# A change to a kernel

A Trainium2 kernel in raw Bass. Each change is traced through the code before it is run; then its result is given, and at the end why.

## The inputs

From the reference program:

~~~python
D_MODEL = 1024
BATCH = 1
SEQ = 256
DEPTH = 2
CHUNK = 64
Q_BLOCK = 128
EPS = 1e-6
N_EVEN = (DEPTH + 1) // 2
N_ODD = DEPTH // 2
A_HEADS = 8
A_NOPE = 64
A_ROPE = 32
A_V = 64
A_Q_LORA = 256
A_KV_LORA = 128
A_THETA = 10000.0
B_HEADS = 8
B_DH = 64
B_LEFT_CHUNKS = 8
B_BAND = B_LEFT_CHUNKS + 1
B_REL_CLIP = 128
EVEN_IN = A_Q_LORA + A_KV_LORA + A_ROPE + 3 * B_HEADS * B_DH
EVEN_MIX = A_HEADS * A_V + B_HEADS * B_DH
C_HEADS = 8
C_DH = 64
C_ROPE = C_DH // 4
ROPE_THETA = 500000.0
C_MIX = C_HEADS * 2 * C_DH
FF_DENSE = 2752
N_EXPERTS = 8
TOP_K = 2
FF_EXPERT = 3584
kernel_name = 'hybrid_mla_band_diffattn_moe_trunk'
_drawn_inputs = setup_inputs
def setup_inputs(seed: int = 0) -> dict:
    key = jax.random.key(seed)
    ks = iter(jax.random.split(key, 40))
    nrm = lambda shape, scale: jax.random.normal(next(ks), shape, jnp.float32) * scale
    gain = lambda shape: 1.0 + nrm(shape, 0.1)
    d = D_MODEL
    x = nrm((BATCH, SEQ, d), 1.0)
    positions = (jax.random.randint(next(ks), (BATCH, 1), 0, 8192, dtype=jnp.int32)
                 + jnp.arange(SEQ, dtype=jnp.int32)[None, :])
    return {
        'x': x,
        'positions': positions,
        'ev_norm_mix': gain((N_EVEN, d)),
        'ev_w_in': nrm((N_EVEN, d, EVEN_IN), d ** -0.5),
        'ev_g_cq': gain((N_EVEN, A_Q_LORA)),
        'ev_g_ckv': gain((N_EVEN, A_KV_LORA)),
        'ev_w_uq': nrm((N_EVEN, A_Q_LORA, A_HEADS, A_NOPE + A_ROPE), A_Q_LORA ** -0.5),
        'ev_w_ukv': nrm((N_EVEN, A_KV_LORA, A_HEADS, A_NOPE + A_V), A_KV_LORA ** -0.5),
        'ev_a_qnorm': gain((N_EVEN, A_NOPE + A_ROPE)),
        'ev_a_knorm': gain((N_EVEN, A_NOPE + A_ROPE)),
        'ev_b_qnorm': gain((N_EVEN, B_DH)),
        'ev_b_knorm': gain((N_EVEN, B_DH)),
        'ev_b_rel_bias': nrm((N_EVEN, B_HEADS, 2 * B_REL_CLIP + 1), 0.5),
        'ev_w_out': nrm((N_EVEN, EVEN_MIX, d), EVEN_MIX ** -0.5),
        'ev_norm_ff': gain((N_EVEN, d)),
        'ev_ff_gate': nrm((N_EVEN, d, FF_DENSE), d ** -0.5),
        'ev_ff_up': nrm((N_EVEN, d, FF_DENSE), d ** -0.5),
        'ev_ff_down': nrm((N_EVEN, FF_DENSE, d), FF_DENSE ** -0.5),
        'od_norm_mix': gain((N_ODD, d)),
        'od_w_qkv': nrm((N_ODD, d, 3 * C_MIX), d ** -0.5),
        'od_c_qnorm': gain((N_ODD, C_DH)),
        'od_c_knorm': gain((N_ODD, C_DH)),
        'od_lam_q1': nrm((N_ODD, C_DH), 0.1),
        'od_lam_k1': nrm((N_ODD, C_DH), 0.1),
        'od_lam_q2': nrm((N_ODD, C_DH), 0.1),
        'od_lam_k2': nrm((N_ODD, C_DH), 0.1),
        'od_c_subnorm': gain((N_ODD, 2 * C_DH)),
        'od_w_out': nrm((N_ODD, C_MIX, d), C_MIX ** -0.5),
        'od_norm_ff': gain((N_ODD, d)),
        'od_router': nrm((N_ODD, d, N_EXPERTS), d ** -0.5),
        'od_ex_gate': nrm((N_ODD, N_EXPERTS, d, FF_EXPERT), d ** -0.5),
        'od_ex_up': nrm((N_ODD, N_EXPERTS, d, FF_EXPERT), d ** -0.5),
        'od_ex_down': nrm((N_ODD, N_EXPERTS, FF_EXPERT, d), FF_EXPERT ** -0.5),
    }
def setup_inputs(seed=0):
    import zlib
    import numpy as np
    out = dict(_drawn_inputs(seed))
    spreads = {}
    factors = {'od_lam_k1': 8.0, 'od_lam_k2': 6.587}
    for name, (base, spread) in spreads.items():
        noise = np.random.default_rng([zlib.crc32(name.encode()), seed]).standard_normal(out[name].shape)
        drawn = base * np.exp(spread * noise) if base else spread * noise
        out[name] = __import__('jax').numpy.asarray(drawn.astype(out[name].dtype))
    for name, factor in factors.items():
        out[name] = (out[name] * factor).astype(out[name].dtype)
    return out
~~~

## The kernel

This version passes the check below. Parts that the changes do not touch are left out, as marked.

~~~python
import math
from contextlib import ExitStack
import numpy as np
import concourse.bass as bass
from concourse import mybir
F32 = mybir.dt.float32
F32R = mybir.dt.float32r
I32 = mybir.dt.int32
ALU = mybir.AluOpType
ACT = mybir.ActivationFunctionType
AX = mybir.AxisListType
P = 128
D = 1024
T = 256
TT = T // P
DC = D // P
# ... lines 17 to 19 left out
A_HEADS, A_NOPE, A_ROPE, A_V, A_QL, A_KVL = 8, 64, 32, 64, 256, 128
A_QK = A_NOPE + A_ROPE
B_HEADS, B_DH, B_CLIP = 8, 64, 128
EVEN_IN = A_QL + A_KVL + A_ROPE + 3 * B_HEADS * B_DH
O_CKV = A_QL
O_KR = O_CKV + A_KVL
O_BQ = O_KR + A_ROPE
O_BK = O_BQ + B_HEADS * B_DH
O_BV = O_BK + B_HEADS * B_DH
C_HEADS, C_DH, C_ROPE = 8, 64, 16
C_MIX = C_HEADS * 2 * C_DH
# ... lines 31 to 34 left out
N = 512
# ... lines 36 to 38 left out
FCH = -(-FF // N)
# ... lines 40 to 48 left out
G_AQ, G_AK, G_BQ, G_BK, G_CQ, G_CK, G_SUB = 35, 36, 37, 38, 39, 40, 41
G_ROWS = 42
# ... lines 51 to 83 left out
STREAM = weight_stream()
DENSE = len(STREAM)
EXPERT = expert_stream()
AT = {item: n for n, item in enumerate(STREAM)}
# ... lines 88 to 113 left out
def trunk(nc, w, out):
    with ExitStack() as ctx:
# ... lines 116 to 118 left out
        def sem(name):
            return ctx.enter_context(nc.semaphore(name))
# ... lines 121 to 124 left out
        xT_hi = sb("xT_hi", [P, DC, T], F32R)
        xT_lo = sb("xT_lo", [P, DC, T], F32R)
        hT_hi = sb("hT_hi", [P, 4, T], F32R)
        hT_lo = sb("hT_lo", [P, 4, T], F32R)
        xs = sb("xs", [P, TT, D])
        ident = sb("ident", [P, P])
# ... lines 131 to 138 left out
        gcol = sb("gcol", [P, G_ROWS])
# ... lines 140 to 156 left out
        psum_l = sb("psum_l", [P, 2 * C_HEADS, TT])
        rinv = sb("rinv", [P, 2 * C_HEADS, TT])
# ... lines 159 to 166 left out
        with ExitStack() as dense_stage:
            work = dense_stage.enter_context(nc.sbuf_tensor("work", [P, WORK], F32))
# ... lines 169 to 189 left out
        u0 = carve(work, 0, TT, EVEN_IN)
        qa = carve(work, 3904, TT, A_HEADS * A_QK)
        kva = carve(work, 5440, TT, A_HEADS * (A_NOPE + A_V))
        ka = carve(work, 7488, TT, A_HEADS * A_QK)
        bias = carve(work, 9024, B_HEADS, T)
        S0 = 7
        s0 = carve(work, 11072, S0, 384)
        qta, kta = carve(tail, 0, A_HEADS, T), carve(tail, 2048, A_HEADS, T)
        qtb, ktb = carve(tail, 4096, B_HEADS // 2, T), carve(tail, 5120, B_HEADS // 2, T)
        pt0 = carve(work, 7488, 2, 384)
# ... lines 200 to 213 left out
        u1 = carve(work, 0, TT, 3 * C_MIX)
# ... lines 215 to 219 left out
        pt1 = carve(work, C_MIX, 2, 384)
# ... lines 221 to 223 left out
        ps = ctx.enter_context(nc.psum_tensor("ps", [P, 8, N], F32))
# ... lines 225 to 240 left out
        unit_used = sem("unit_used")
# ... lines 242 to 289 left out
        max_ready = sem("max_ready")
        exp_done = sem("exp_done")
        diff_done = sem("diff_done")
        p_psum = sem("p_psum")
        p_turned = sem("p_turned")
        p_turned_mla = sem("p_turned_mla")
# ... lines 296 to 301 stand in the diff
        router_ready = sem("router_ready")
        h_ready = sem("h_ready")
        lam_sums = sem("lam_sums")
# ... lines 305 to 335 left out
        y_hi_ready = sem("y_hi_ready")
        y_lo_ready = sem("y_lo_ready")
        y_psum = sem("y_psum")
        scatter_psum = sem("scatter_psum")
# ... lines 340 to 346 stand in the diff
            return slice(j % 2 * P, (j % 2 + 1) * P)
# ... lines 348 to 357 stand in the diff
        assert FF - (FCH - 1) * N <= 2 * P
        n_gains = 16
        n_rows = 9
        IN_J = -(-EVEN_IN // N)
        QKV_J = 3 * C_MIX // N
        def cols(j, total):
# ... lines 364 to 369 stand in the diff
        def gains(first, n, width):
            return gcol[:, first:first + n].unsqueeze(2).to_broadcast([P, n, width])
# ... lines 372 to 375 left out
        def _(sp):
            for t in range(TT):
                sp.dma_start(h[:, t, :], w["x"][0, t * P:(t + 1) * P, :]).then_inc(x_landed[t], 16)
            def other_gains():
                sp.wait_ge(gain_ones, 1)
                for first, name in ((G_FF0, "ev_norm_ff"), (G_MIX1, "od_norm_mix"), (G_FF1, "od_norm_ff")):
                    sp.dma_start(gain_rows[first:first + DC, :], w[name][0].rearrange("(k p) -> k p", p=P)).then_inc(gains_landed, 16)
                sp.dma_start(gain_rows[G_C:G_C + 2, :], w["ev_g_cq"][0].rearrange("(k p) -> k p", p=P)).then_inc(gains_landed, 16)
                sp.dma_start(gain_rows[G_C + 2:G_C + 3, :], w["ev_g_ckv"]).then_inc(gains_landed, 16)
                sp.dma_start(gain_rows[G_SUB:G_SUB + 1, :], w["od_c_subnorm"]).then_inc(gains_landed, 16)
# ... lines 386 to 476 left out
        def _(act):
            chain = [0]
            def link(ins):
                chain[0] += 1
                ins.then_inc(act_chain, 1)
                act.wait_ge(act_chain, chain[0])
# ... lines 483 to 494 left out
            def split_to(end):
                for n in range(done[0], min(end, DENSE)):
                    if n == 0:
                        act.wait_ge(first_landed, 16)
                        act.activation(w_hi[:, 0, 0:UNIT // 2], raw[:, 0, 0:UNIT // 2], ACT.Copy).then_inc(first_hi, 1)
                        act.wait_ge(landed[0], 16)
                        act.activation(w_hi[:, 0, UNIT // 2:UNIT], raw[:, 0, UNIT // 2:UNIT], ACT.Copy).then_inc(hi_ready, 1)
                        continue
                    act.wait_ge(landed[raw_of(n)], 16 * landings(n))
                    if n >= SPLIT:
                        act.wait_ge(unit_used, n - SPLIT + 1)
                    for r, a, m in pieces(n):
                        ins = act.activation(w_hi[0:r, n % SPLIT, a:a + m], raw[0:r, raw_of(n), a:a + m], ACT.Copy)
                    ins.then_inc(hi_ready, 1)
                done[0] = max(done[0], end)
# ... lines 510 to 525 left out
            def norm_roots(k):
                act.wait_ge(act_chain, chain[0])
                act.activation(root[:, 2 * k:2 * k + TT], ssq[:, 2 * k:2 * k + TT], ACT.Sqrt,
                               scale=1.0 / D, bias=eps[:, 0:1]).then_inc(root_ready, 1)
            def project(kind, layer, u, total, chunks):
                for j in chunks:
# ... lines 532 to 534 left out
                    if j == 0:
                        act.wait_ge(rstd_ready, 2 * layer + 1)
                    act.wait_ge(unit_used, n + 1)
                    act.activation(u[:, 0, a:a + m], ps[:, 4 + 2 * (j % 2), 0:m], ACT.Copy,
                                   scale=rstd[:, 4 * layer:4 * layer + 1]).then_inc(proj_act[layer], 1)
            def turn_q(f, dst, rows, col):
                act.wait_ge(qk_psum, f + 1)
                act.activation(dst, blocks(f % 4)[0:rows], ACT.Copy, scale=gcol[0:rows, col:col + 1]).then_inc(q_turned, 1)
            def exponentials(u, unit, s, slot):
                act.wait_ge(max_ready, unit + 1)
                act.activation(s[:, slot, 0:P], s[:, slot, 0:P], ACT.Exp, scale=-1.0,
                               bias=negmax[:, u, 0:1], accum_out=psum_l[:, u, 0:1])
                act.activation(s[:, slot, P:384], s[:, slot, P:384], ACT.Exp, scale=-1.0,
                               bias=negmax[:, u, 1:2], accum_out=psum_l[:, u, 1:2]).then_inc(exp_done, 1)
            def turn_p(head, pt):
# ... lines 550 to 563 stand in the diff
            norm_part(0, 1)
            split_to(1)
            norm_part(0, 2)
# ... lines 567 to 600 left out
            act.activation(rs[:, 32:48], ss[:, 32:48], ACT.Sqrt, scale=1.0 / A_ROPE, bias=eps[:, 0:1]).then_inc(a_roots, 1)
# ... lines 602 to 604 left out
            act.activation(sq_b, u0[:, :, O_BQ:O_BV], ACT.Square).then_inc(u_squared, 1)
            act.wait_ge(u_sums, 2)
            act.activation(rs[:, 48:80], ss[:, 48:80], ACT.Sqrt, scale=1.0 / B_DH, bias=eps[:, 0:1]).then_inc(u_roots, 1)
# ... lines 608 to 610 left out
                    turn_q(4 * t + 2 * half, qta[0:A_QK, 4 * half:4 * half + 4, t * P:(t + 1) * P], A_QK, G_AQ)
            for t in range(TT):
                turn_q(8 + 2 * t, qtb[:, :, t * P:(t + 1) * P], P, G_BQ)
# ... lines 614 to 628 stand in the diff
            norm_square(1, 0)
            norm_part(6, 1)
            norm_square(1, 1)
# ... lines 632 to 635 left out
            for j in range(FCH + 1):
                for t in range(TT):
                    if j < FCH:
                        split_to(AT["gate", j, t] + SPLIT + 1)
                    if j >= 1:
                        m = cols(j - 1, FF)[1]
                        whole, s = m // P, TT * (j - 1) + t
                        bank = LAST_BANK if j == FCH and t == 1 else 3
# ... lines 644 to 668 left out
            for m in range(2):
# ... lines 670 to 675 left out
                act.activation(part_groups(rs, m), part_groups(ss, m), ACT.Sqrt, scale=1.0 / C_DH, bias=eps[:, 0:1]).then_inc(u_roots, 1)
            project("qkv", 1, u1, 3 * C_MIX, range(4, QKV_J))
            for t in range(TT):
# ... lines 679 to 685 stand in the diff
                act.activation(half_heads(rs, half), half_heads(ss, half), ACT.Sqrt, scale=1.0 / (2 * C_DH), bias=eps[:, 0:1]).then_inc(o_roots, 1)
            for i in range(C_HEADS + TURN_LAG):
                if i < C_HEADS:
                    for m in range(2):
                        exponentials(2 * i + m, A_HEADS + B_HEADS + 2 * i + m, s1, (2 * i + m) % S1)
                if i == C_HEADS:
                    load_root_table()
                if i == C_HEADS + 1:
                    square_outputs(0)
# ... lines 695 to 704 stand in the diff
                act.wait_ge(landed[r], i * (16 * len(EXPERT) // RAW) + 16 * (DENSE_LANDINGS[r] + q // RAW + 1))
                act.wait_ge(unit_used, i * len(EXPERT) + DENSE + q - SPLIT + 1)
                act.activation(w_hi[:, (DENSE + q) % SPLIT, :], raw[:, r, :], ACT.Copy).then_inc(hi_ready, 1)
            def gathered_hi(p, half):
                act.wait_ge(gather_psum, 4 * p + 2 * half + 1)
                bank = GATHER_BANK[2 * half]
                act.activation(xT_hi[:, 4 * half:4 * half + 4, :], ps[:, bank:bank + 2, :].rearrange("p b (c n) -> p (b c) n", n=T),
                               ACT.Copy).then_inc(x_hi_ready, 1)
            def gathered_lo(p, half):
                act.wait_ge(gather_psum, 4 * p + 2 * half + 2)
                bank = GATHER_BANK[2 * half + 1]
                act.activation(xT_lo[:, 4 * half:4 * half + 4, :], ps[:, bank:bank + 2, :].rearrange("p b (c n) -> p (b c) n", n=T),
                               ACT.Copy).then_inc(x_lo_ready, 1)
# ... lines 718 to 729 left out
            def expert(i, even, p, begun, gathers):
                first = i * len(EXPERT) + DENSE
# ... lines 732 to 812 left out
        def _(dve):
            chain = [0]
            def link(ins):
                chain[0] += 1
                ins.then_inc(vec_chain, 1)
                dve.wait_ge(vec_chain, chain[0])
# ... lines 819 to 823 left out
            def split_to(end):
                for n in range(done[0], min(end, DENSE)):
                    dve.wait_ge(hi_ready, n + 1)
                    for r, a, m in pieces(n):
                        ins = dve.tensor_tensor(w_lo[0:r, n % SPLIT, a:a + m], raw[0:r, raw_of(n), a:a + m],
                                                w_hi[0:r, n % SPLIT, a:a + m].bitcast(F32), ALU.subtract)
                    ins.then_inc(lo_ready, 1)
                done[0] = max(done[0], end)
# ... lines 832 to 885 left out
            def copy_out(kind, layer, u, total, j):
# ... lines 887 to 889 left out
                dve.wait_ge(unit_used, AT[kind, j, 1] + 1)
                dve.tensor_scalar(u[:, 1, a:a + m], ps[:, 5 + 2 * (j % 2), 0:m], rstd[:, 4 * layer + 1:4 * layer + 2], None,
                                  ALU.mult).then_inc(proj_vec[layer], 1)
# ... lines 893 to 899 left out
            def turn_k(f, dst, rows, col):
                dve.wait_ge(qk_psum, f + 1)
                dve.tensor_scalar(dst, blocks(f % 4)[0:rows], gcol[0:rows, col:col + 1], None, ALU.mult).then_inc(k_turned, 1)
            def scores(u, unit, s, slot, factor, added, slot_head):
                dve.wait_ge(scores_psum, unit + 1)
# ... lines 905 to 929 stand in the diff
            norm_scale(0, G_MIX0, 0, 0)
            norm_scale(0, G_MIX0, 0, 1)
# ... lines 932 to 940 left out
            dve.tensor_copy(rel[:, 2 * B_CLIP + 1:384],
                            rel[:, 2 * B_CLIP:2 * B_CLIP + 1].to_broadcast([B_HEADS, 383 - 2 * B_CLIP])).then_inc(rel_extended, 1)
# ... lines 943 to 1036 left out
            dve.tensor_copy(kh[:, :, :, A_NOPE:A_QK], kr.unsqueeze(2).to_broadcast([P, TT, A_HEADS, A_ROPE])).then_inc(qk_normed, 1)
            dve.wait_ge(u_squared, 2)
            dve.tensor_reduce(ss[:, 48:80].rearrange("p (t g) -> p t g", t=TT),
                              sq_b.rearrange("p t (g d) -> p t g d", d=B_DH), AX.X, ALU.add).then_inc(u_sums, 1)
# ... lines 1041 to 1043 left out
            for t in range(TT):
                heads = u0[:, t, O_BQ:O_BV].rearrange("p (g d) -> p g d", d=B_DH)
                ins = dve.tensor_tensor(heads, heads, rs[:, 48 + 16 * t:64 + 16 * t].unsqueeze(2).to_broadcast([P, 16, B_DH]), ALU.mult)
            ins.then_inc(qk_normed, 1)
            turn_mla_keys(1)
# ... lines 1049 to 1084 stand in the diff
            for j in range(FCH + 1):
                for t in range(TT):
                    if j < FCH:
                        split_to(AT["gate", j, t] + SPLIT + 1)
                    if j >= 1:
                        m = cols(j - 1, FF)[1]
                        whole, s = m // P, TT * (j - 1) + t
                        bank = LAST_BANK if j == FCH and t == 1 else 3
# ... lines 1093 to 1097 left out
                        dve.tensor_tensor(hT_lo[v], blocks(bank, whole), hT_hi[v].bitcast(F32), ALU.subtract).then_inc(ff_hT, 1)
# ... lines 1099 to 1148 left out
            for i in range(C_HEADS + DIFF_LAG):
                if i < C_HEADS:
                    for m in range(2):
                        scores(2 * i + m, 16 + 2 * i + m, s1, (2 * i + m) % S1, C_DH ** -0.5, (mask[:, 0:P], mask[:, P:384]),
                               16 + i - S1 // 2 if i >= S1 // 2 else None)
                if i == C_HEADS // 2:
                    split_to(AT["out1", 0, 0] + 2)
# ... lines 1156 to 1162 stand in the diff
                dve.wait_ge(o_squared, half + 1)
                dve.tensor_reduce(half_heads(ss, half), squares, AX.X, ALU.add).then_inc(o_sums, 1)
                dve.wait_ge(o_roots, half + 1)
                link(dve.reciprocal(half_heads(rs, half), half_heads(rs, half)))
                r = half_heads(rs, half)
# ... lines 1168 to 1178 stand in the diff
                k = (DENSE + q) % SPLIT
                dve.tensor_tensor(w_lo[:, k, :], raw[:, raw_of(DENSE + q), :], w_hi[:, k, :].bitcast(F32),
                                  ALU.subtract).then_inc(lo_ready, 1)
# ... lines 1182 to 1365 left out
        def _(pe):
            def split(n):
                pe.wait_ge(lo_ready, n + 1)
                k = {"uq": 2, "ukv": 1, "out0": 2, "out1": 2, "down": 2}.get(STREAM[n][0], 4)
                m = pieces(n)[0][2] if len(pieces(n)) == 1 else 2 * D
                return [x[:, n % SPLIT, 0:m].rearrange("p (k n) -> p k n", k=k) for x in (w_hi, w_lo)]
            def product(out, x_hi, x_lo, hi, lo, start, stop):
                pe.matmul(out, x_hi, hi, start=start, stop=False)
                pe.matmul(out, x_hi, lo, start=False, stop=False)
                return pe.matmul(out, x_lo, hi, start=False, stop=stop)
# ... lines 1376 to 1385 left out
            def last_unit(stage, k, rows, x_hi, x_lo, hi, lo, stop):
                for f in range(4):
                    t, half = quarter(f)
                    tok, col = slice(t * P, (t + 1) * P), slice(half * N, (half + 1) * N)
                    for c, r in enumerate(rows):
                        ins = product(ps[:, 4 + TT * t + half, :], x_hi[0:r, c, tok], x_lo[0:r, c, tok], hi[0:r, c, col], lo[0:r, c, col],
                                      False, c == len(rows) - 1)
                    ins.then_inc(out_psum if f < 3 else unit_used, 1)
                    if f == 2:
                        norm_turn(k, 0)
                for f in range(1, 4):
                    norm_turn(k, f)
            def first_unit():
                for c in range(4):
# ... lines 1400 to 1403 left out
                    for t in range(TT):
                        if c == 0:
                            pe.wait_ge(xT_ready, t + 1)
                        tok, col = slice(t * P, (t + 1) * P), slice(c * N, (c + 1) * N)
                        ins = product(ps[:, 4 + t, :], xT_hi[:, c, tok], xT_lo[:, c, tok], w_hi[:, 0, col], w_lo[:, 0, col], c == 0, False)
                ins.then_inc(unit_used, 1)
            def project(layer, kind, total, k, chunks):
                for j in chunks:
                    m = cols(j, total)[1]
                    for u in range(2):
# ... lines 1414 to 1416 left out
                        hi, lo = split(AT[kind, j, u])
                        for t in range(TT):
# ... lines 1419 to 1424 left out
                            tok = slice(t * P, (t + 1) * P)
# ... lines 1426 to 1429 left out
                        ins.then_inc(unit_used, 1)
# ... lines 1431 to 1438 left out
            def turn_heads(f, src, rows):
                if f % 12 >= 4:
                    pe.wait_ge(k_turned if f % 2 else q_turned, f // 2 - 1)
                for n in range(4):
# ... lines 1443 to 1456 stand in the diff
                else:
                    pe.wait_ge(p_turned, head - A_HEADS + 1)
# ... lines 1459 to 1501 stand in the diff
                            t, nn = divmod(n, 2)
                            tok, col = slice(t * P, (t + 1) * P), slice(nn * N, (nn + 1) * N)
                            ins = product(ps[:, 4 + n, :], xT_hi[:, k, tok], xT_lo[:, k, tok], hi[:, c, col], lo[:, c, col],
                                          k == 0, False)
                    ins.then_inc(unit_used, 1)
# ... lines 1507 to 1509 left out
            pe.transpose(ps[:, 7, 0:DC], gain_rows[0:DC, :], ident[0:DC, 0:DC]).then_inc(mix_turned, 1)
# ... lines 1511 to 1515 left out
            pe.transpose(ps[:, 3, 0:G_ROWS], gain_rows[:, :], ident[0:G_ROWS, 0:G_ROWS]).then_inc(gains_turned, 1)
            project(0, "in", EVEN_IN, 0, range(1, UP_AFTER))
            pe.wait_ge(c_ready, TT)
            hi, lo = split(AT["uq", 0, 0])
# ... lines 1520 to 1525 left out
            hi, lo = split(AT["ukv", 0, 0])
# ... lines 1527 to 1532 left out
            ins.then_inc(unit_used, 1)
# ... lines 1534 to 1541 left out
            for t in range(TT):
                for m, first in enumerate((O_BQ, O_BK)):
                    turn_heads(8 + 2 * t + m, lambda n: u0[:, t, first + n * P:first + (n + 1) * P], P)
# ... lines 1545 to 1551 stand in the diff
                    pair, m = divmod(i - A_HEADS, 2)
                    r = slice(m * B_DH, (m + 1) * B_DH)
                    scores(i, lambda t: qtb[r, pair, t * P:(t + 1) * P], lambda n: ktb[r, pair, 0:n])
# ... lines 1555 to 1569 stand in the diff
                for n in range(-(-m // P)):
                    k = min(P, m - n * P)
                    ins = pe.transpose(ps[0:k, bank, n * P:(n + 1) * P], prod[:, t, n * P:n * P + k], ident[:, :])
                ins.then_inc(ff_turned, 1)
            for j in range(FCH + 1):
                for part, kind in enumerate(("gate", "up")):
                    for u in range(2):
                        if j < FCH:
                            m = cols(j, FF)[1]
                            hi, lo = split(AT[kind, j, u])
                            for t in range(TT):
# ... lines 1581 to 1586 left out
                                tok = slice(t * P, (t + 1) * P)
# ... lines 1588 to 1596 left out
                if j >= 1:
                    pe.wait_ge(ff_hT, TT * j)
                    if j == FCH:
                        hi, lo = split(AT["qkv", 0, 0] - 1)
                        last_unit(1, 2, [min(P, FF - k * P) for k in range(4 * (j - 1), FK)], hT_hi, hT_lo, hi, lo, True)
                        break
                    for k in range(4 * (j - 1), min(4 * j, FK)):
                        if k % 2 == 0:
                            hi, lo = split(AT["down", j - 1, k % 4 // 2])
                        r = min(P, FF - k * P)
                        for n in range(4):
                            t, nn = divmod(n, 2)
                            tok, col = slice(t * P, (t + 1) * P), slice(nn * N, (nn + 1) * N)
# ... lines 1610 to 1626 left out
            for i in range(C_HEADS + VALUE_LAG):
                if i < C_HEADS:
                    for m in range(2):
                        r = slice(m * C_DH, (m + 1) * C_DH)
                        scores(16 + 2 * i + m, lambda t: qtc[r, i, t * P:(t + 1) * P], lambda n: ktc[r, i, 0:n])
# ... lines 1632 to 1642 stand in the diff
                pe.wait_ge(hT_copied, f + 1)
                for c in range(4 * half, 4 * half + 4):
                    ins = pe.matmul(ps[:, 4 + t, 0:E], hT[:, c, t * P:(t + 1) * P], router_g[:, c, :], start=(c == 0), stop=(c == DC - 1))
# ... lines 1646 to 1652 left out
            def gather(r, bank, width):
                part, half = (xg_hi, xg_lo)[r % 2], r // 2
                each = N // width
                for c in range(4):
                    at = slice(c % each * width, (c % each + 1) * width)
# ... lines 1658 to 1661 left out
            def scatter(i, count, odd):
                pe.wait_ge(selT_ready, count)
                for n in range(4):
                    nn, t = divmod(n, 2)
                    if t == 0:
                        pe.wait_ge(y_lo_ready, 2 * i + nn + 1)
                    tok, col = slice(t * P, (t + 1) * P), slice(nn * N, (nn + 1) * N)
# ... lines 1669 to 1675 left out
            def expert(i, even, p, begun, gathers, tok):
# ... lines 1677 to 1687 left out
                first = i * len(EXPERT) + DENSE
                for q, (kind, j, u) in enumerate(EXPERT):
# ... lines 1690 to 1696 left out
                    hi, lo = w_hi[:, k, :], w_lo[:, k, :]
                    if kind == "down":
                        last = j == ECH - 1 and u == 1
                        for c, nn in ([(0, 0), (1, 0), (0, 1), (1, 1)] if last else [(0, 0), (0, 1), (1, 0), (1, 1)]):
                            col = slice(c * D + nn * N, c * D + (nn + 1) * N)
# ... lines 1702 to 1705 left out
                    else:
                        bank = 2 * (j % 2) + (kind == "up")
# ... lines 1708 to 1711 left out
                        for c in range(4):
                            col = slice(c * N, (c + 1) * N)
# ... lines 1714 to 1800 left out
~~~

## The check

Each version is built for the chip and then run in the instruction-level simulator with its race detector on. The run must end, and the outputs must be finite and agree with the reference within bounds. A version can fail by a data race, a semaphore race, a deadlock, NaN or inf, wrong values, a read of memory that it has not written, or a refusal by the build. The simulator fills memory that was never written with NaN and refuses most reads of bytes that still belong to an earlier tile.

## Change 1, to the kernel above

~~~diff
--- before.py
+++ after.py
@@ -296,6 +296,10 @@
         pv_done = sem("pv_done")
         outputs_ready = sem("outputs_ready")
         y_ready = sem("y_ready")
+        head_out = sem("head_out")
+        chunk_psum = sem("chunk_psum")
+        chunk_hi = sem("chunk_hi")
+        chunk_ready = sem("chunk_ready")
         yT_psum = sem("yT_psum")
         yT_hi = sem("yT_hi")
         yT_ready = sem("yT_ready")
@@ -340,7 +344,11 @@
         scatter_read = sem("scatter_read")
         stored = sem("stored")
         SCORE_BANKS = (0, 1, 6)
+        CHUNK_BANK = 1
+        ALONE_SCORES, ALONE_P = 8, 4
         DIFF_LAG, TURN_LAG, VALUE_LAG = 2, 3, 5
+        CHUNK_TURN, CHUNK_USE = VALUE_LAG + 2, VALUE_LAG + 4
+        STREAMED = DC - 2
         def part_groups(x, m):
             return x[:, 0:TT * 2 * C_GROUPS].rearrange("p (t g) -> p t g", t=TT)[:, :, m * C_GROUPS:(m + 1) * C_GROUPS]
         def side(j):
@@ -348,10 +356,24 @@
         def half_heads(x, half):
             return x[:, 0:TT * C_HEADS].rearrange("p (t g) -> p t g", t=TT)[:, :, half * C_HEADS // 2:(half + 1) * C_HEADS // 2]
         def score_bank(unit):
-            return SCORE_BANKS[unit % len(SCORE_BANKS)]
-        def output_bank(layer, n):
-            per, width = (2, 2 * C_DH) if layer else (4, A_V)
-            return 4 + n // per % 2, [t * per * width + n % per * width for t in range(TT)]
+            if unit < 16:
+                return unit % 2 if unit < ALONE_SCORES else 0
+            return SCORE_BANKS[unit % 16 % len(SCORE_BANKS)]
+        def score_before(unit):
+            if unit < 16:
+                return unit - (2 if unit <= ALONE_SCORES else 1)
+            return unit - len(SCORE_BANKS)
+        def p_bank(head):
+            return 2 if ALONE_P <= head < 16 else 2 + head % 2
+        def p_before(head):
+            return head - (1 if ALONE_P < head <= 16 else 2)
+        def output_bank(n):
+            return 4 + n // 2 % 2, [t * 4 * C_DH + n % 2 * 2 * C_DH for t in range(TT)]
+        def head_output(n):
+            bank = 4 + n % 3 if n < ALONE_P else 3
+            return ps[:, bank, 0:TT * A_V].rearrange("p (t d) -> p t d", t=TT)
+        def chunk(x, c):
+            return x[:, c, :].rearrange("p (t n) -> p t n", t=TT)
         GATHER_BANK = (2, 0, 2, 0)
         FIRST_BANK = (2, 0, 4, 2)
         LAST_BANK = (4 * (FCH - 1) + 1) % 3
@@ -364,6 +386,7 @@
             return j * N, min(N, total - j * N)
         def blocks(bank, n=4):
             return ps[:, bank, 0:n * P].rearrange("p (a b) -> p a b", b=P)
+        turned_chunk = blocks(CHUNK_BANK, TT)
         def quarter(f):
             half, t = divmod(f, 2)
             return t, half
@@ -550,14 +573,16 @@
                 act.wait_ge(p_psum, head + 1)
                 if head >= 2:
                     act.wait_ge(pv_done, head - 1)
-                act.activation(pt[:, head % 2, :], ps[:, 2 + head % 2, 0:384], ACT.Copy).then_inc(p_turned, 1)
-            def turn_y(layer, half):
+                act.activation(pt[:, head % 2, :], ps[:, p_bank(head), 0:384], ACT.Copy).then_inc(p_turned, 1)
+            def turn_y(half):
                 for t in range(TT):
                     f = 2 * half + t
-                    act.wait_ge(yT_psum, 4 * layer + f + 1)
-                    scale = 1.0 if layer == 0 else gcol[:, G_SUB:G_SUB + 1]
+                    act.wait_ge(yT_psum, f + 1)
                     act.activation(xT_hi[:, 4 * half:4 * half + 4, t * P:(t + 1) * P], blocks(f), ACT.Copy,
-                                   scale=scale).then_inc(yT_hi, 1)
+                                   scale=gcol[:, G_SUB:G_SUB + 1]).then_inc(yT_hi, 1)
+            def turn_chunk(c):
+                act.wait_ge(chunk_psum, c + 1)
+                act.activation(chunk(xT_hi, c), turned_chunk, ACT.Copy).then_inc(chunk_hi, 1)
             act.wait_ge(consts_ready, 1)
             load_root_table()
             norm_part(0, 0)
@@ -614,15 +639,18 @@
             act.wait_ge(lam_sums, 1)
             act.activation(lams[:, 2:4], lams[:, 0:2], ACT.Exp).then_inc(lam_exps, 1)
             out0 = AT["out0", 0, 0]
-            for i in range(A_HEADS + B_HEADS + TURN_LAG):
+            heads = A_HEADS + B_HEADS
+            for i in range(heads + CHUNK_TURN):
                 if i in (4, 7, 10):
                     split_to(out0 + i // 3)
-                if i < A_HEADS + B_HEADS:
+                if i < heads:
                     exponentials(i, i, s0, i % S0)
-                if i >= A_HEADS + TURN_LAG:
+                if A_HEADS + TURN_LAG <= i < heads + TURN_LAG:
                     turn_p(i - TURN_LAG, pt0)
-            turn_y(0, 0)
-            turn_y(0, 1)
+                if i > CHUNK_TURN and (i - CHUNK_TURN) % 2:
+                    turn_chunk((i - CHUNK_TURN) // 2)
+                if i == heads:
+                    split_to(out0 + 4)
             split_to(WIDE_FROM + SPLIT - 1)
             load_root_table()
             norm_part(6, 0)
@@ -679,7 +707,7 @@
                 for half in range(2):
                     turn_q(12 + 4 * t + 2 * half, qtc[:, 4 * half:4 * half + 4, t * P:(t + 1) * P], P, G_CQ)
             def square_outputs(half):
-                act.wait_ge(outputs_ready, 4 + 2 * half + 2)
+                act.wait_ge(outputs_ready, 2 * half + 2)
                 act.activation(sqo[:, :, half * N:(half + 1) * N], xs[:, :, half * N:(half + 1) * N], ACT.Square).then_inc(o_squared, 1)
             def output_roots(half):
                 act.wait_ge(o_sums, half + 1)
@@ -695,10 +723,10 @@
                 if i >= TURN_LAG:
                     turn_p(A_HEADS + B_HEADS + i - TURN_LAG, pt1)
             output_roots(0)
-            turn_y(1, 0)
+            turn_y(0)
             square_outputs(1)
             output_roots(1)
-            turn_y(1, 1)
+            turn_y(1)
             split_to(DENSE)
             def split_unit(i, q):
                 r = raw_of(DENSE + q)
@@ -905,25 +933,24 @@
                 if slot_head is not None:
                     dve.wait_ge(p_psum, slot_head + 1)
                 for t, (a, n) in enumerate(((0, P), (P, T))):
-                    ins = dve.tensor_tensor_reduce(out=s[:, slot, a:a + n], in0=ps[:, score_bank(unit % 16), a:a + n], in1=added[t],
+                    ins = dve.tensor_tensor_reduce(out=s[:, slot, a:a + n], in0=ps[:, score_bank(unit), a:a + n], in1=added[t],
                                                    scale=-factor, scalar=3e38, op0=ALU.add, op1=ALU.min, accum_out=negmax[:, u, t:t + 1])
                 ins.then_inc(max_ready, 1)
             def turn_p(head, pt):
                 dve.wait_ge(p_psum, head + 1)
                 if head >= 2:
                     dve.wait_ge(pv_done, head - 1)
-                dve.tensor_copy(pt[:, head % 2, :], ps[:, 2 + head % 2, 0:384]).then_inc(p_turned_mla, 1)
-            def low_y(layer, half):
+                dve.tensor_copy(pt[:, head % 2, :], ps[:, p_bank(head), 0:384]).then_inc(p_turned_mla, 1)
+            def low_y(half):
                 for t in range(TT):
                     f = 2 * half + t
                     v = (slice(None), slice(4 * half, 4 * half + 4), slice(t * P, (t + 1) * P))
-                    dve.wait_ge(yT_hi, 4 * layer + f + 1)
-                    if layer == 0:
-                        ins = dve.tensor_tensor(xT_lo[v], blocks(f), xT_hi[v].bitcast(F32), ALU.subtract)
-                    else:
-                        ins = dve.scalar_tensor_tensor(out=xT_lo[v], in0=blocks(f), scalar=gcol[:, G_SUB:G_SUB + 1],
-                                                       in1=xT_hi[v].bitcast(F32), op0=ALU.mult, op1=ALU.subtract)
-                    ins.then_inc(yT_ready, 1)
+                    dve.wait_ge(yT_hi, f + 1)
+                    dve.scalar_tensor_tensor(out=xT_lo[v], in0=blocks(f), scalar=gcol[:, G_SUB:G_SUB + 1],
+                                             in1=xT_hi[v].bitcast(F32), op0=ALU.mult, op1=ALU.subtract).then_inc(yT_ready, 1)
+            def low_chunk(c):
+                dve.wait_ge(chunk_hi, c + 1)
+                dve.tensor_tensor(chunk(xT_lo, c), turned_chunk, chunk(xT_hi, c).bitcast(F32), ALU.subtract).then_inc(chunk_ready, 1)
             dve.wait_ge(mix_turned, 1)
             dve.tensor_copy(gcol[:, 0:DC], ps[:, 7, 0:DC]).then_inc(mix_ready, 1)
             dve.wait_ge(mix_ready, 1)
@@ -1049,36 +1076,45 @@
             project("in", 0, u0, EVEN_IN, range(UP_AFTER + 1, IN_J))
             for t in range(TT):
                 turn_k(8 + 2 * t + 1, ktb[:, :, t * P:(t + 1) * P], P, G_BK)
-            def head_outputs(layer, g):
-                per, width, step = (2, 2 * C_DH, 2) if layer else (4, A_V, 1)
-                first = g * per
-                dve.wait_ge(pv_done, 16 * layer + first + per)
-                if not layer:
-                    link(dve.reciprocal(rinv[:, first:first + per, :], psum_l[:, first:first + per, :]))
-                n = per * width
-                r = rinv[:, first * step:(first + per) * step, :].rearrange("p (k s) t -> p s t k", s=step)[:, 0]
-                bank = output_bank(layer, first)[0]
-                dve.tensor_tensor(xs[:, :, g * n:(g + 1) * n].rearrange("p t (k d) -> p t k d", d=width),
-                                  ps[:, bank, 0:TT * n].rearrange("p (t k d) -> p t k d", t=TT, d=width),
-                                  r.unsqueeze(3).to_broadcast([P, TT, per, width]), ALU.mult).then_inc(outputs_ready, 1)
+            def head_reciprocals(g):
+                dve.wait_ge(exp_done, 4 * g + 4)
+                link(dve.reciprocal(rinv[:, 4 * g:4 * g + 4, :], psum_l[:, 4 * g:4 * g + 4, :]))
+            def head_normed(n):
+                dve.wait_ge(pv_done, n + 1)
+                dve.tensor_tensor(xs[:, :, n * A_V:(n + 1) * A_V], head_output(n),
+                                  rinv[:, n, :].unsqueeze(2).to_broadcast([P, TT, A_V]), ALU.mult).then_inc(head_out, 1)
+            def head_outputs(g):
+                first, n = 2 * g, 4 * C_DH
+                dve.wait_ge(pv_done, 16 + first + 2)
+                r = rinv[:, 2 * first:2 * first + 4, :].rearrange("p (k s) t -> p s t k", s=2)[:, 0]
+                bank = output_bank(first)[0]
+                dve.tensor_tensor(xs[:, :, g * n:(g + 1) * n].rearrange("p t (k d) -> p t k d", k=2),
+                                  ps[:, bank, 0:TT * n].rearrange("p (t k d) -> p t k d", t=TT, k=2),
+                                  r.unsqueeze(3).to_broadcast([P, TT, 2, 2 * C_DH]), ALU.mult).then_inc(outputs_ready, 1)
             out0 = AT["out0", 0, 0]
-            for u in range(A_HEADS + B_HEADS):
+            heads = A_HEADS + B_HEADS
+            for u in range(heads + CHUNK_TURN + 1):
                 if u in (6, 9, 12):
                     split_to(out0 + u // 3 - 1)
-                if u < A_HEADS:
+                if u % 4 == VALUE_LAG % 4 and VALUE_LAG <= u < heads + VALUE_LAG:
+                    head_reciprocals((u - VALUE_LAG) // 4)
+                if VALUE_LAG < u <= heads + VALUE_LAG:
+                    head_normed(u - VALUE_LAG - 1)
+                if u >= heads:
+                    added = None
+                elif u < A_HEADS:
                     added, factor = (mask[:, 0:P], mask[:, P:384]), A_QK ** -0.5
                 else:
                     row = bias[:, u - A_HEADS, :]
                     added, factor = (row[:, P:T], row), B_DH ** -0.5
-                scores(u, u, s0, u % S0, factor, added, u - S0 if u >= S0 else None)
+                if u < heads:
+                    scores(u, u, s0, u % S0, factor, added, u - S0 if u >= S0 else None)
                 if TURN_LAG <= u < A_HEADS + TURN_LAG:
                     turn_p(u - TURN_LAG, pt0)
-                if u in (10, 14):
-                    head_outputs(0, (u - 10) // 4)
-            for g in (2, 3):
-                head_outputs(0, g)
-            low_y(0, 0)
-            low_y(0, 1)
+                if u > CHUNK_TURN + 1 and (u - CHUNK_TURN) % 2 == 0:
+                    low_chunk((u - CHUNK_TURN) // 2 - 1)
+                if u == heads + 1:
+                    split_to(out0 + 4)
             split_to(WIDE_FROM + 1)
             add_and_norm(0, AT["out0", 0, DC // 2 - 1], 1, G_FF0, 6)
             split_to(WIDE_FROM + SPLIT)
@@ -1156,7 +1192,7 @@
                 if i >= DIFF_LAG:
                     difference(i - DIFF_LAG)
                 if i in (7, 9):
-                    head_outputs(1, (i - 7) // 2)
+                    head_outputs((i - 7) // 2)
             def output_norm(half):
                 heads = xs[:, :, half * N:(half + 1) * N].rearrange("p t (g d) -> p t g d", d=2 * C_DH)
                 squares = sqo[:, :, half * N:(half + 1) * N].rearrange("p t (g d) -> p t g d", d=2 * C_DH)
@@ -1168,11 +1204,11 @@
                 dve.tensor_tensor(heads, heads, r.unsqueeze(3).to_broadcast([P, TT, C_HEADS // 2, 2 * C_DH]), ALU.mult).then_inc(y_ready, 1)
             output_norm(0)
             for g in (2, 3):
-                head_outputs(1, g)
-            low_y(1, 0)
+                head_outputs(g)
+            low_y(0)
             split_to(AT["out1", 0, 0] + 3)
             output_norm(1)
-            low_y(1, 1)
+            low_y(1)
             split_to(DENSE)
             def split_unit(i, q):
                 dve.wait_ge(hi_ready, i * len(EXPERT) + DENSE + q + 1)
@@ -1443,14 +1479,14 @@
                     ins = pe.transpose(ps[0:rows, f % 4, n * P:(n + 1) * P], src(n), ident[:, :])
                 ins.then_inc(qk_psum, 1)
             def scores(unit, q, k):
-                if unit % 16 >= len(SCORE_BANKS):
-                    pe.wait_ge(max_ready, unit - len(SCORE_BANKS) + 1)
-                b = score_bank(unit % 16)
+                if score_before(unit) >= 0:
+                    pe.wait_ge(max_ready, score_before(unit) + 1)
+                b = score_bank(unit)
                 pe.matmul(ps[:, b, 0:P], q(0), k(P), start=True, stop=True)
                 pe.matmul(ps[:, b, P:384], q(1), k(T), start=True, stop=True).then_inc(scores_psum, 1)
-            def keep_busy(count):
+            def keep_busy(count, x):
                 for n in range(count):
-                    pe.matmul(ps[:, 7, :], xT_hi[:, n, 0:P], xT_hi[:, 0:2, :].rearrange("p c n -> p (c n)"), start=True, stop=True)
+                    pe.matmul(ps[:, 7, :], x[:, n, 0:P], x[:, 0:2, :].rearrange("p c n -> p (c n)"), start=True, stop=True)
             def wait_turned(head):
                 if head < A_HEADS:
                     pe.wait_ge(p_turned_mla, head + 1)
@@ -1459,43 +1495,59 @@
             def turn_p(head, ready, count, s, slot):
                 pe.wait_ge(ready, count)
                 if head >= 2:
-                    wait_turned(head - 2)
+                    wait_turned(p_before(head))
                 for n in range(3):
-                    ins = pe.transpose(ps[:, 2 + head % 2, n * P:(n + 1) * P], s[:, slot, n * P:(n + 1) * P], ident[:, :])
+                    ins = pe.transpose(ps[:, p_bank(head), n * P:(n + 1) * P], s[:, slot, n * P:(n + 1) * P], ident[:, :])
                 ins.then_inc(p_psum, 1)
-            def weigh_values(layer, n, pt, v, width):
-                head = 16 * layer + n
-                bank, at = output_bank(layer, n)
-                per = 2 if layer else 4
+            def weigh_values(head, out0, out1, pt, v):
                 wait_turned(head)
-                if n % per == 0 and n >= 2 * per:
-                    pe.wait_ge(outputs_ready, 4 * layer + n // per - 1)
                 p = pt[:, head % 2, :]
-                out0, out1 = (ps[:, bank, a:a + width] for a in at)
                 pe.matmul(out0, p[:, 0:P], v(0), start=True, stop=True)
                 pe.matmul(out1, p[:, P:2 * P], v(0), start=True, stop=False)
                 pe.matmul(out1, p[:, 2 * P:384], v(1), start=False, stop=True).then_inc(pv_done, 1)
-            def out_projection(layer):
+            def turn_chunk(c):
+                pe.wait_ge(head_out, 2 * c + 2)
+                if c:
+                    pe.wait_ge(chunk_ready, c)
+                else:
+                    pe.wait_ge(max_ready, ALONE_SCORES)
+                for t in range(TT):
+                    ins = pe.transpose(turned_chunk[:, t, :], xs[:, t, c * P:(c + 1) * P], ident[:, :])
+                ins.then_inc(chunk_psum, 1)
+            def chunk_products(layer, c, tiles):
+                pe.wait_ge(chunk_ready, c + 1)
+                if c == 0:
+                    pe.wait_ge(head_out, ALONE_P)
+                hi, lo = split(AT[f"out{layer}", 0, c // 2])
+                for t in tiles:
+                    for nn in range(2):
+                        tok, col = slice(t * P, (t + 1) * P), slice(nn * N, (nn + 1) * N)
+                        ins = product(ps[:, 4 + TT * t + nn, :], xT_hi[:, c, tok], xT_lo[:, c, tok], hi[:, c % 2, col], lo[:, c % 2, col],
+                                      c == 0, False)
+                if c % 2 and t == TT - 1:
+                    ins.then_inc(unit_used, 1)
+            def out_last(layer):
+                u = DC // 2 - 1
+                hi, lo = split(AT[f"out{layer}", 0, u])
+                last_unit(2 * layer, 2 * layer + 1, (P, P), xT_hi[:, 2 * u:2 * u + 2, :], xT_lo[:, 2 * u:2 * u + 2, :], hi, lo, True)
+            def out_projection():
                 def turn(half):
-                    if layer:
-                        pe.wait_ge(y_ready, half + 1)
-                    else:
-                        pe.wait_ge(outputs_ready, 2 * half + 2)
+                    pe.wait_ge(y_ready, half + 1)
                     for t in range(TT):
                         for n in range(4):
                             c = 4 * half + n
                             ins = pe.transpose(ps[:, 2 * half + t, n * P:(n + 1) * P], xs[:, t, c * P:(c + 1) * P], ident[:, :])
                         ins.then_inc(yT_psum, 1)
                 turn(0)
-                pe.wait_ge(outputs_ready, 4 * layer + 4)
+                pe.wait_ge(outputs_ready, 4)
                 for u in range(DC // 2):
                     if u == 1:
                         turn(1)
-                    pe.wait_ge(yT_ready, 4 * layer + 2 * (u // 2) + 2)
-                    hi, lo = split(AT[f"out{layer}", 0, u])
+                    pe.wait_ge(yT_ready, 2 * (u // 2) + 2)
                     if u == DC // 2 - 1:
-                        last_unit(2 * layer, 2 * layer + 1, (P, P), xT_hi[:, 2 * u:2 * u + 2, :], xT_lo[:, 2 * u:2 * u + 2, :], hi, lo, True)
+                        out_last(1)
                         break
+                    hi, lo = split(AT["out1", 0, u])
                     for c in range(2):
                         k = 2 * u + c
                         for n in range(4):
@@ -1545,7 +1597,7 @@
             pe.wait_ge(q_turned, 6)
             pe.wait_ge(k_turned, 6)
             heads = A_HEADS + B_HEADS
-            for i in range(heads + VALUE_LAG):
+            for i in range(heads + CHUNK_TURN):
                 if i < A_HEADS:
                     scores(i, lambda t: qta[0:A_QK, i, t * P:(t + 1) * P], lambda n: kta[0:A_QK, i, 0:n])
                 elif i < heads:
@@ -1555,15 +1607,25 @@
                 if TURN_LAG <= i < heads + TURN_LAG:
                     n = i - TURN_LAG
                     turn_p(n, exp_done, n + 1, s0, n % S0)
-                keep_busy(2)
-                if i >= VALUE_LAG:
+                c, t = divmod(i - CHUNK_USE - 1, 2)
+                if c < 0:
+                    keep_busy(2, hT_hi)
+                elif c < STREAMED:
+                    chunk_products(0, c, [t])
+                if VALUE_LAG <= i < heads + VALUE_LAG:
                     n = i - VALUE_LAG
+                    if n >= 3:
+                        pe.wait_ge(head_out, n if n > ALONE_P else 1)
+                    out0, out1 = (head_output(n)[:, t, :] for t in range(TT))
                     if n < A_HEADS:
-                        weigh_values(0, n, pt0, lambda t: kva[:, t, n * P + A_NOPE:(n + 1) * P], A_V)
+                        weigh_values(n, out0, out1, pt0, lambda t: kva[:, t, n * P + A_NOPE:(n + 1) * P])
                     else:
                         c = O_BV + (n - A_HEADS) * B_DH
-                        weigh_values(0, n, pt0, lambda t: u0[:, t, c:c + B_DH], B_DH)
-            out_projection(0)
+                        weigh_values(n, out0, out1, pt0, lambda t: u0[:, t, c:c + B_DH])
+                if i > CHUNK_TURN and (i - CHUNK_TURN) % 2:
+                    turn_chunk((i - CHUNK_TURN) // 2)
+            pe.wait_ge(chunk_ready, DC)
+            out_last(0)
             def turn_hidden(j, t, bank):
                 m = cols(j, FF)[1]
                 pe.wait_ge(ff_prod, TT * j + t + 1)
@@ -1632,11 +1694,15 @@
                 if TURN_LAG <= i < C_HEADS + TURN_LAG:
                     n = i - TURN_LAG
                     turn_p(16 + n, diff_done, n + 1, s1, 2 * n % S1)
-                keep_busy(2)
+                keep_busy(2, xT_hi)
                 if i >= VALUE_LAG:
                     n = i - VALUE_LAG
-                    weigh_values(1, n, pt1, lambda t: u1[:, t, 2 * C_MIX + n * P:2 * C_MIX + (n + 1) * P], 2 * C_DH)
-            out_projection(1)
+                    if n % 2 == 0 and n >= 4:
+                        pe.wait_ge(outputs_ready, n // 2 - 1)
+                    bank, at = output_bank(n)
+                    out0, out1 = (ps[:, bank, a:a + 2 * C_DH] for a in at)
+                    weigh_values(16 + n, out0, out1, pt1, lambda t: u1[:, t, 2 * C_MIX + n * P:2 * C_MIX + (n + 1) * P])
+            out_projection()
             pe.wait_ge(router_ready, 1)
             for f in range(4):
                 t, half = quarter(f)
~~~

### Trace

1. The hunks in order.
 - Semaphores `head_out`, `chunk_psum`, `chunk_hi` and `chunk_ready` are added.
 - Constants and helpers: `CHUNK_BANK = 1`, `ALONE_SCORES, ALONE_P = 8, 4`, `CHUNK_TURN` = 7, `CHUNK_USE` = 9, `STREAMED` = 6. `score_bank`, `score_before`, `p_bank`, `p_before`, `output_bank(n)`, `head_output`, `chunk` and `turned_chunk` cover banks 0-6.
 - ACT: `turn_p` uses `p_bank`; `turn_y(half)` serves layer 1 only; `turn_chunk` is new; the layer-0 loop runs i = 0..22; `square_outputs` drops its offset of 4.
 - DVE: `scores` and `turn_p` take the new banks; `low_y(half)`; `low_chunk`, `head_reciprocals` and `head_normed` are new; the loop runs u = 0..23; layer-1 calls are renumbered.
 - PE: `scores`, `keep_busy(count, x)`, `turn_p`, `weigh_values`, `turn_chunk`, `chunk_products`, `out_last`, `out_projection`, and both attention loops.

2. Score banks. Units 0..7 use banks 0 and 1 in turn; units 8..15 use bank 0. `score_before` gives 6 for unit 8, and unit 6 was in bank 0; unit 9 gives 8, unit 15 gives 14. Each wait `max_ready >= before + 1` covers the last reader of that bank. Units 16 and up use `unit % 16 % 3`; unit 16 waits for max_ready 14, already met, and unit 19 waits for 17 (unit 16, bank 0). DVE reads the same `score_bank(unit)` with the global number, 16 + 2i + m. Closed.

3. P banks. Heads 0..3 use 2,3,2,3; heads 4..15 use bank 2. `p_before(4)` = 2 (bank 2), `p_before(5)` = 4, `p_before(8)` = 7, which means p_turned_mla 8. Head 16 gives 15 (bank 2); head 17 gives 15, its bank 3 having held no P block since head 3; head 18 gives 16. Both `turn_p` readers use `p_bank(head)`. Closed.

4. Head outputs. n = 0,1,2,3 use banks 4,5,6,4; later heads use bank 3, columns 0:128, as [P,2,64].
 - n = 3 waits for head_out 1: head 0 has been read from bank 4.
 - n = 4 takes bank 3 from P head 3. Its head_out wait is only 1, so is head 3 still being read? `wait_turned(4)` asks for p_turned_mla 5, so DVE's copy of head 3 is done.
 - n = 5 waits for head_out 5, so head 4 was read; n = 15 waits for 15.
 - Within the bank, out1's `start=True` clears has_written bits after out0's one matmul is complete; the Trainium skill says bits, not data, are cleared. Values stay right.

5. Reciprocals. u = 5,9,13,17 give g = 0..3 and wait for exp_done 4,8,12,16. The increment is on the second Exp of a unit; ACT is strict FIFO, so the first half's sum is written too. Unit 4g+3 gets its scores at u = 4g+3, two trips before the wait, so DVE does not block itself. The `link` waits before `rinv` is used. `head_normed(n)` runs at u = n + 6, after g = n // 4 at u = 5 + 4g. `rinv[:, n, :]` is [P,2], broadcast to [P,2,64], matching `xs` and `head_output`. Only one tensor input is in PSUM. Closed.

6. Chunk bank. PE turns chunk c at i = 2c + 8 (8..22). c = 0 waits for max_ready 8: unit 7, bank 1's last score, has been read. It also waits for head_out 2, giving columns 0:128 of `xs`. c = 7 waits for head_out 16. ACT waits for chunk_psum c + 1 and writes `xT_hi[:, c]`; DVE waits for chunk_hi c + 1, so the two do not read bank 1 together; PE's next turn waits for chunk_ready c + 1. No bank collision.

7. Could ACT overwrite `xT_hi` still wanted by the input projection? Those matmuls precede the transpose that raises chunk_psum, and the Trainium skill has PE's matmuls completing in program order. `xT_lo` follows through chunk_hi. `keep_busy` would conflict, but it now reads `hT_hi` until i = 9.

8. Is `hT_hi[:, 0:2]` written by then? The writer is in left-out lines. The up-projection of c_q (256 wide, two blocks) needs F32R hi and lo operands while `xT` is still needed for `range(UP_AFTER + 1, IN_J)`, which makes `hT` the natural holder, filling blocks 0 and 1. Not proved by printed lines. The next writer is the FF stage, after PE has passed these reads.

9. Products. i = 10 gives c = 0, t = 0 (banks 4,5); i = 11 gives t = 1 (banks 6,7); i = 21 gives c = 5, t = 1; i = 22 gives c = 6, not below 6. c = 0 waits for head_out 4, so banks 4, 5 and 6 were read; bank 7 held only `keep_busy` results, also by PE. Every bank begins with `start` at c = 0; `last_unit` adds chunks 6 and 7. `unit_used` rises at c = 1, 3, 5 and in `last_unit`: four, one per unit.

10. Deadlock. At trip u DVE needs: `head_normed(u-6)`, pv_done u - 5, raised at PE trip u - 1; `scores(u)`, PE trip u; `turn_p(u-3)`, pv_done u - 4, raised at PE trip u by head u - 5. That head needs head_out u - 5 (this DVE trip, earlier) and its turned copy from trip u - 2. `low_chunk(c)` at u = 2c + 9 needs ACT trip 2c + 8 and PE trip 2c + 8, whose chunk_ready c came from DVE trip 2c + 7. PE's products at i = 2c + 10 need chunk_ready c + 1 from DVE trip 2c + 9. Every edge goes back or to an earlier line of the trip. The last trips, PE and ACT 22 and DVE 23, handle c = 7, then PE waits for chunk_ready 8. No cycle.

11. Weight splits. ACT: up to out0+1, +2, +3 at i = 4, 7, 10, and +4 at 16; DVE at u = 6, 9, 12, 17. PE needs units 0..2 at i = 10, 14, 18 and the last after its loop. Unit out0+3 on ACT waits for unit_used out0 + 4 - SPLIT. Even with SPLIT = 3 that is unit out0, raised at PE trip 13, before ACT trip 16 is required. SPLIT is in left-out lines; the earlier version split out0+2 before any out0 use, so SPLIT is at least 3.

12. After the loop `last_unit` calls `norm_turn`, whose destination lines are left out. If it takes banks 0-3, all are free: unit 15's scores (through exp_done 16), bank 1 (chunk_ready 8), P head 15 (`wait_turned(15)`), bank 3 (head_out 16).

13. Layer 1 counts. `outputs_ready` now rises only four times: the waits are n//2 - 1, 2 and 4 for ACT, and 4 for PE. yT counts run 1..4 in all three engines. `output_bank` gives banks 4,4,5,5 with columns t*256 + n%2*128, as `head_outputs` reads. n = 4 waits for 1 and n = 6 for 2. The printed renumbering is consistent; a waiter in left-out lines cannot be seen.

14. Weighing. The riskiest access is the first product into banks 4-7 while early heads' outputs sit there; `pe.wait_ge(head_out, ALONE_P)` closes it. Bank 1 is closed by `pe.wait_ge(max_ready, ALONE_SCORES)`. What remains open is the unseen writer of `hT_hi`, which is likely in place. The forecast is a pass.

Verdict before the run: it passes the check (chance of passing: 86 in 100).

### Result

The version passed the check. It also gave the right result on a Trainium2 chip.

## Why change 1 passed

A near version failed with a data race:

~~~text
PsumBankConflict: PSUM bank conflict (core 0): DVE READ(ps) and the earlier PE WRITE(ps) both use PSUM bank 2, partitions 0-31, and nothing orders them: the earlier instruction is PE instruction #351 and engine DVE is only synchronized with PE instructions through #346.
Prior Instruction I-6497 :  PE Matmult out=[dt.float32@ps_set+1280:[[4096, 128], [1, 128]]] in=[dt.float32@ident_set:[[128, 128], [1, 128]], dt.float32@work_set+12864:[[13760, 128], [1, 128]]] start_tensor_calc=True stop_tensor_calc=True is_transpose=True tile_size=(128, 128) tile_position=(0, 0)  update:S[p_psum]++1
[cut]
~~~

From that version to this one (the hunks that bear on the fault; 8 others are left out):

~~~diff
--- before.py
+++ after.py
@@ -344,6 +344,7 @@
         scatter_read = sem("scatter_read")
         stored = sem("stored")
-        SCORE_BANKS = ((0, 1), (0, 1, 6))
-        SPARE_COLS = 384
+        SCORE_BANKS = (0, 1, 6)
+        CHUNK_BANK = 1
+        ALONE_SCORES, ALONE_P = 8, 4
         DIFF_LAG, TURN_LAG, VALUE_LAG = 2, 3, 5
         CHUNK_TURN, CHUNK_USE = VALUE_LAG + 2, VALUE_LAG + 4
@@ -356,11 +357,20 @@
             return x[:, 0:TT * C_HEADS].rearrange("p (t g) -> p t g", t=TT)[:, :, half * C_HEADS // 2:(half + 1) * C_HEADS // 2]
         def score_bank(unit):
-            banks = SCORE_BANKS[unit // 16]
-            return banks[unit % 16 % len(banks)]
+            if unit < 16:
+                return unit % 2 if unit < ALONE_SCORES else 0
+            return SCORE_BANKS[unit % 16 % len(SCORE_BANKS)]
+        def score_before(unit):
+            if unit < 16:
+                return unit - (2 if unit <= ALONE_SCORES else 1)
+            return unit - len(SCORE_BANKS)
+        def p_bank(head):
+            return 2 if ALONE_P <= head < 16 else 2 + head % 2
+        def p_before(head):
+            return head - (1 if ALONE_P < head <= 16 else 2)
         def output_bank(n):
             return 4 + n // 2 % 2, [t * 4 * C_DH + n % 2 * 2 * C_DH for t in range(TT)]
         def head_output(n):
-            return ps[:, 2 + n % 2, SPARE_COLS:SPARE_COLS + TT * A_V].rearrange("p (t d) -> p t d", t=TT)
-        turned_chunk = ps[:, 0:TT, SPARE_COLS:SPARE_COLS + P]
+            bank = 4 + n % 3 if n < ALONE_P else 3
+            return ps[:, bank, 0:TT * A_V].rearrange("p (t d) -> p t d", t=TT)
         def chunk(x, c):
             return x[:, c, :].rearrange("p (t n) -> p t n", t=TT)
@@ -1486,7 +1496,7 @@
                 pe.wait_ge(ready, count)
                 if head >= 2:
-                    wait_turned(head - 2)
+                    wait_turned(p_before(head))
                 for n in range(3):
-                    ins = pe.transpose(ps[:, 2 + head % 2, n * P:(n + 1) * P], s[:, slot, n * P:(n + 1) * P], ident[:, :])
+                    ins = pe.transpose(ps[:, p_bank(head), n * P:(n + 1) * P], s[:, slot, n * P:(n + 1) * P], ident[:, :])
                 ins.then_inc(p_psum, 1)
             def weigh_values(head, out0, out1, pt, v):
@@ -1601,6 +1615,6 @@
                 if VALUE_LAG <= i < heads + VALUE_LAG:
                     n = i - VALUE_LAG
-                    if n >= 2:
-                        pe.wait_ge(head_out, n - 1)
+                    if n >= 3:
+                        pe.wait_ge(head_out, n if n > ALONE_P else 1)
                     out0, out1 = (head_output(n)[:, t, :] for t in range(TT))
                     if n < A_HEADS:
~~~

The delicate place is where early head outputs and P blocks meet in PSUM. Here `bank = 4 + n % 3 if n < ALONE_P else 3` and `return 2 if ALONE_P <= head < 16 else 2 + head % 2` keep them apart. Heads 0 to 3 put their outputs in banks 4, 5, 6, 4. For heads 4 to 15, P uses bank 2 alone and outputs use bank 3. `wait_turned(4)` covers P head 3, which was in bank 3.

In the near version `head_output` used bank `2 + n % 2`, columns 384 and up, beside P of the same parity. The message's write is at 1280, which is bank 2, column 256. Its source, 12864, is slot 4 of `s0` at column 256. Slot 4 holds head 4 or 11, and only head 4 went to bank 2. The DVE read is not a P copy, because `wait_turned` and `p_psum` order those with PE's transposes. It is the read of an even head's output, and head 2 is weighed after P head 4 is turned, so it is `head_normed(0)`. Apart from `exp_done`, P head 4 waited only for `wait_turned(head - 2)`, that is head 2's copy, and head 1's weighing had no `head_out` wait. Nothing therefore made PE wait for the read of head 0's output before that write.

The message, like the Trainium skill, applies the rule by bank: disjoint columns do not help. The passing run shows no such conflict.

The trace in hindsight. The forecast was right. Step 4 decided it, with step 3: outputs in banks 4, 5, 6, 4 and then 3, and P alone in bank 2 from head 4. Step 6 closes another shared bank, bank 1, and step 10 the order of the waits. Step 8 rested on a guess about the writer of `hT_hi`, step 12 on left-out lines of `norm_turn`, step 11 partly on a bound for `SPLIT`, and step 13 left unseen waiters open. The pass settles these for the simulator; the correct result on the chip agrees with it.

To carry over. When a change places a new PSUM result in a bank that another engine reads or PE refills, check each later write to that bank against the earlier read by bank, not by column, and find the wait that covers that reader.
